# A change to a kernel

A Trainium2 kernel in raw Bass. Each change is traced through the code before it is run; then its result is given, and at the end why.

## The inputs

From the reference program:

~~~python
D_MODEL = 1024
BATCH = 1
SEQ = 256
DEPTH = 2
HEAD_DIM = 64
NSA_HEADS = 8
NSA_KV_HEADS = 2
NSA_GROUP = NSA_HEADS // NSA_KV_HEADS
MOBA_HEADS = 8
MIX_WIDTH = (NSA_HEADS + MOBA_HEADS) * HEAD_DIM
ROT_DIM = HEAD_DIM // 4
ROPE_THETA = 500000.0
CMP_LEN = 32
CMP_STRIDE = 16
CMP_HIDDEN = 256
SLC_BLOCK = 64
SLC_TOPN = 16
WINDOW = 512
MOBA_BLOCK = 256
MOBA_TOPK = 3
Q_BLOCK = 128
SLC_CHUNK = 128
MOBA_CHUNK = 32
D_FF = 2816
EPS = 1e-6
NEG = -1e30
FORCE_BONUS = 1e4
NSA_Q_COLS = NSA_HEADS * HEAD_DIM
NSA_KV_COLS = 3 * 2 * NSA_KV_HEADS * HEAD_DIM
NSA_GATE_COLS = NSA_HEADS * 3
MOBA_COLS = 3 * MOBA_HEADS * HEAD_DIM
IN_COLS = NSA_Q_COLS + NSA_KV_COLS + NSA_GATE_COLS + MOBA_COLS
A_HEADS = 8
IDX_HEADS = 4
IDX_DIM = 64
TOPK_MAX = 256
B_HEADS = 4
B_VDIM = 2 * HEAD_DIM
D_A = A_HEADS * HEAD_DIM
D_B = B_HEADS * B_VDIM
FFN_HIDDEN = -(-8 * D_MODEL // (3 * 256)) * 256
ROPE_THETA_2 = 10000.0
DENSE_Q_BLOCK = 128
SPARSE_Q_BLOCK = 32
POS_OFFSET_MAX = 4096
def setup_inputs(seed=0):
    out = dict(first_inputs(seed))
    for name, value in second_inputs(seed + 1).items():
        if name != "x":
            out[name + "_2"] = value
    return out
def setup_inputs(seed=0):
    import zlib
    import numpy as np
    out = dict(_drawn_inputs(seed))
    spreads = {}
    factors = {'pos_ck': 4.485,
     'norm_ffn2': 2.704,
     'a_q_norm_2': 8.0,
     'a_k_norm_2': 8.0,
     'idx_k_norm_2': 3.909,
     'b_q_norm_2': 6.398,
     'b_k_norm_2': 6.788,
     'b_subln_2': 3.718,
     'ffn_norm_2': 2.725}
    for name, (base, spread) in spreads.items():
        noise = np.random.default_rng([zlib.crc32(name.encode()), seed]).standard_normal(out[name].shape)
        drawn = base * np.exp(spread * noise) if base else spread * noise
        out[name] = __import__('jax').numpy.asarray(drawn.astype(out[name].dtype))
    for name, factor in factors.items():
        out[name] = (out[name] * factor).astype(out[name].dtype)
    return out
~~~

## The kernel

This version passes the check below. Parts that the changes do not touch are left out, as marked.

~~~python
import math
from contextlib import ExitStack
import concourse.bass as bass
from concourse import mybir
import numpy as np
ALU = mybir.AluOpType
ACT = mybir.ActivationFunctionType
AX = mybir.AxisListType
F32 = mybir.dt.float32
F32R = mybir.dt.float32r
I32 = mybir.dt.int32
P = 128
SEQ = 256
TT_ = SEQ // P
DM = 1024
# ... lines 16 to 18 left out
DH = 64
DEPTH = 2
EPS = 1e-6
NEG = -1e30
TAKEN = -3e38
# ... lines 24 to 26 left out
WIN1 = [(0, 512), (512, 512), (1024, 280), (1304, 512), (1816, 512), (2328, 512)]
WIN2 = [(0, 512), (512, 512), (1024, 512), (1536, 324), (1860, 512), (2372, 512), (2884, 512)] + \
# ... lines 29 to 32 left out
U_UP, U_DOWN, U_OUT = 2 * FT, FT, 4
P1_FFN1 = 0
P1_WIN = P1_FFN1 + U_UP + U_DOWN
P1_CK = P1_WIN + 2 * len(WIN1)
P1_OUT = P1_CK + 4
P1_FFN2 = P1_OUT + U_OUT
U1 = P1_FFN2 + U_UP + U_DOWN
P2_WIN = 0
P2_UPA = P2_WIN + 2 * len(WIN2)
P2_UPB = P2_UPA + 2
P2_OUT = P2_UPB + 2
P2_FFN = P2_OUT + U_OUT
# ... lines 45 to 55 left out
        self.l, self.units, self.base, self.base_slots, self.before = l, units, base_units, base_slots, before
# ... lines 57 to 69 left out
def build(nc, I, out):
    L = DEPTH
    with ExitStack() as ctx:
        def sb(name, shape, dt=F32):
            return ctx.enter_context(nc.sbuf_tensor(name, shape, dt))
        def sem(name):
            return ctx.enter_context(nc.semaphore(name))
# ... lines 77 to 80 left out
        xn = sb("xn", [P, 2, DM])
        aT_hi = sb("aT_hi", [P, KC, SEQ], F32R)
        aT_lo = sb("aT_lo", [P, KC, SEQ], F32R)
        att = sb("att", [P, 2304])
        ident = sb("ident", [P, P])
        causal = sb("causal", [P, 384])
# ... lines 87 to 89 left out
        gain_cols = sb("gain_cols", [P, 80])
        gain_l = sb("gain_l", [P, 3, KC])
# ... lines 92 to 105 stand in the diff
        with ExitStack() as r:
            def rb(name, shape, dt=F32):
                return r.enter_context(nc.sbuf_tensor(name, shape, dt))
            proj1 = rb("proj1", [P, 2, IN1])
            tt1 = rb("tt1", [P, 18, SEQ])
# ... lines 111 to 130 left out
        gates1 = sb("gates1", [P, 2, 24])
# ... lines 132 to 137 left out
        row_gain = rg[:, :, :, :, :].rearrange("p a b c d -> p (a b c d)")[:, 0:DM]
        ms = sb("ms", [P, 66])
        lam = sb("lam", [P, 3])
        iw = sb("iw", [P, 2, 4])
        m8 = sb("m8", [P, 2, 8])
        twice1 = tt1[:, 10:14, :].rearrange("p a n -> p (a n)").rearrange("p (i k e d) -> p i k e d", i=2, k=4, e=2)
# ... lines 144 to 151 stand in the diff
        h1 = att[0:30, 480:992].rearrange("p (k n) -> p k n", k=2)
        flat = att[:, 992:992 + 960].rearrange("p (k c g n) -> p k c g n", k=2, c=16, g=2)
        ps = ctx.enter_context(nc.psum_tensor("ps", [P, 8, 512], F32))
# ... lines 155 to 162 left out
        x_stored = sem("x_stored")
        consts_ready = sem("consts_ready")
        gains_T = sem("gains_T")
        gains_ready = sem("gains_ready")
        x_ready = sem("x_ready")
# ... lines 168 to 173 stand in the diff
        stage_ready = sem("stage_ready")
        silu_done = sem("silu_done")
        g_ready = sem("g_ready")
# ... lines 177 to 180 left out
        proj_act = sem("proj_act")
        proj_dve = sem("proj_dve")
# ... lines 183 to 185 left out
        tj_act = sem("tj_act")
        tj_dve = sem("tj_dve")
# ... lines 188 to 206 left out
        scores_done = sem("scores_done")
        scores_masked = sem("scores_masked")
        probs_ready = sem("probs_ready")
        probs_T = sem("probs_T")
        pT_ready = sem("pT_ready")
        attn_done = sem("attn_done")
        attn_evac = sem("attn_evac")
# ... lines 214 to 252 left out
        ITEM1 = [0, 2, None, None, 4, 6, 8, 10, 12, 14, 16]
# ... lines 254 to 259 stand in the diff
            def load(st, p, pieces, it=0):
                sp.wait_ge(units_split, st.freed(p, it))
                assert len(pieces) == 2
                for dst, src in pieces:
                    sp.dma_start(dst, src).then_inc(loaded[p % SLOTS], 16)
# ... lines 265 to 328 left out
            with sp.Fori(0, L) as l:
# ... lines 330 to 333 left out
                for name, m in (("a_q_norm_2", 64), ("a_k_norm_2", 64), ("idx_k_norm_2", 64), ("b_q_norm_2", 64),
                                ("b_k_norm_2", 64), ("b_subln_2", 128), ("diff_lambda_2", 256), ("lam_init", 2)):
                    src = I[name][bass.ds(l, 1)]
                    if name == "diff_lambda_2":
                        src = src.rearrange("a b c -> a (b c)")
# ... lines 339 to 345 stand in the diff
                for u in range(2):
                    wide(st, l, P2_UPA + u, I["w_up_a_2"], 256 * u)
# ... lines 348 to 357 left out
        def _(pool):
            def select(ap, pattern, base, fill, op):
                nc.gpsimd.drain()
                nc.gpsimd.affine_select(out=ap, in_=ap, compare_op=op, fill=fill, base=base, pattern=pattern,
                                        channel_multiplier=1)
            nc.gpsimd.memset(ident[:, :], 0.0)
            nc.gpsimd.memset(causal[:, :], 0.0)
# ... lines 365 to 372 stand in the diff
            pool.sem_inc(consts_ready, 1)
            with pool.Fori(0, L) as l:
                pool.wait_ge(proj_act, l * len(WIN1) + 2)
                pool.wait_ge(proj_dve, l * len(WIN1) + 2)
                pool.sem_inc(wait_over, 1)
# ... lines 378 to 401 left out
        def _(act):
            def split(st, p, it=0, m=None, c=4):
# ... lines 404 to 406 left out
                src, dst = raw[:, s, :], w_hi[:, s, :]
                if m is not None:
                    src, dst = (a.rearrange("p (c n) -> p c n", c=c)[:, :, 0:m] for a in (src, dst))
                nc.scalar.activation(dst, src, ACT.Copy).then_inc(units_hi, 1)
            def norm(X):
                for i in range(2):
                    act.wait_ge(x_ready, X * 2 + (i + 1))
                    nc.scalar.activation(xn[:, i, :], x[:, i, :], ACT.Square, accum_out=ss[:, i:i + 1])
                nc.scalar.drain()
                act.sem_inc(squares, 1)
# ... lines 417 to 422 stand in the diff
                    for k in range(2):
                        o = nc.scalar.activation(aT_hi[:, 2 * b + k, :], ps[:, 4 + b, SEQ * k:SEQ * k + SEQ],
# ... lines 425 to 438 stand in the diff
                    act.wait_ge(g_T, F * FT + t + 1)
                    nc.scalar.activation(gT_hi[:, bass.ds(t * 2, 2), :],
                                         ps[:, 4 + b % 2, :].rearrange("p (c n) -> p c n", c=2), ACT.Copy)\
                        .then_inc(gT_hi_done, 1)
                for t in range(3):
                    tile(t, p0 + 2 * t, first=(t == 0))
                with act.Fori(0, 4) as it:
                    tile(it * 2 + 3, p0 + 6, it)
                    tile(it * 2 + 4, p0 + 8, it)
                keep(FT - 1, FT - 1)
                for u in range(U_DOWN - 2):
# ... lines 450 to 466 stand in the diff
                            .then_inc(proj_act, 1)
                for args in nxt:
# ... lines 469 to 492 stand in the diff
                        nc.scalar.activation(pT_sb[:, k % 2, :], ps[:, 6 + k % 2, 0:384], ACT.Copy)\
# ... lines 494 to 509 stand in the diff
                for k, dst in enumerate((kflat_hi, vflat_hi)):
                    o = nc.scalar.activation(dst[:, 0:480], att[:, 992 + 480 * k:992 + 480 * k + 480], ACT.Copy)
# ... lines 512 to 520 left out
                nc.scalar.activation(cex, csc, ACT.Exp, scale=DH ** -0.5).then_inc(c_exp, 1)
                for i in range(2):
                    act.wait_ge(c_T, l * 4 + 2 * i + 1)
                    nc.scalar.activation(pcT[0:NCMP, 0:4, :], ps[0:NCMP, 4 + 2 * i, :]
                                         .rearrange("p (h n) -> p h n", h=4), ACT.Copy).then_inc(cT_ready, 1)
# ... lines 526 to 542 stand in the diff
                act.wait_ge(rope_arg, n + 1)
                nc.scalar.activation(cs2[:, n, :, :], att[:, 64 * n:64 * n + 64].rearrange("p (i f) -> p i f", i=2),
# ... lines 545 to 556 stand in the diff
                act.wait_ge(proj_dve, l * 11 + (12 + 11))
                sq = att[:, 0:2048].rearrange("p (i n) -> p i n", i=2)
                nc.scalar.activation(sq, proj2[:, :, 0:1024], ACT.Square).then_inc(head_sq, 1)
                act.wait_ge(head_sq_used, l * 2 + 1)
                nc.scalar.activation(sq, proj2[:, :, 1860:2884], ACT.Square).then_inc(head_sq, 1)
                for i in range(2):
                    nc.scalar.activation(att[:, 2048 + 64 * i:2112 + 64 * i], proj2[:, i, 1792:1856], ACT.Square,
                                         accum_out=ms[:, 64 + i:65 + i])
                nc.scalar.drain()
                act.sem_inc(head_sq, 1)
                act.wait_ge(head_ms, l + 1)
# ... lines 568 to 586 stand in the diff
                stage(l * 4 + 9)
                split(st, P2_OUT)
                split(st, P2_OUT + 1)
# ... lines 590 to 601 stand in the diff
            def split(st, p, it=0, m=None, c=4):
                s = p % SLOTS
                dve.wait_ge(units_hi, st.index(p, it) + 1)
                a, h, o = raw[:, s, :], w_hi[:, s, :].bitcast(F32), w_lo[:, s, :]
# ... lines 606 to 624 stand in the diff
                    for k in range(2):
                        c = 2 * b + k
                        src = ps[:, 4 + b, SEQ * k:SEQ * k + SEQ]
                        hi = aT_hi[:, c, :].bitcast(F32)
                        if gain is None:
                            o = V.tensor_tensor(aT_lo[:, c, :], src, hi, ALU.subtract)
                        else:
                            o = V.scalar_tensor_tensor(aT_lo[:, c, :], src, gain_l[:, gain, c:c + 1], hi,
                                                       ALU.mult, ALU.subtract)
                    o.then_inc(stage_ready, 1)
            def residual(st, R, p_last, scale):
                for i in range(2):
                    if i == 0:
                        dve.wait_ge(down_done, R + 1)
                    else:
                        dve.wait_ge(units_used, st.used(p_last))
                    for n in range(2):
# ... lines 642 to 655 stand in the diff
                    dve.wait_ge(gT_hi_done, F * FT + t + 1)
                    V.tensor_tensor(gT_lo[:, bass.ds(t * 2, 2), :],
                                    ps[:, 4 + b % 2, :].rearrange("p (c n) -> p c n", c=2),
                                    gT_hi[:, bass.ds(t * 2, 2), :].bitcast(F32), ALU.subtract).then_inc(gT_ready, 1)
                for t in range(3):
                    tile(t, p0 + 2 * t, first=(t == 0))
                with dve.Fori(0, 4) as it:
                    tile(it * 2 + 3, p0 + 6, it)
                    tile(it * 2 + 4, p0 + 8, it)
                keep(FT - 1, FT - 1)
                for u in range(U_DOWN - 2):
                    split(st, p0 + U_UP + 2 + u)
# ... lines 668 to 740 stand in the diff
            dve.wait_ge(setup_loaded, 16 * 11)
# ... lines 742 to 744 left out
            dve.sem_inc(x_ready, 2)
            with dve.Fori(0, L) as l:
                st = stream1(l)
# ... lines 748 to 763 stand in the diff
                T = l * TJ1
                tj(T, 1, tt1[:, 2:4, :])
                for k in range(2):
                    dve.wait_ge(tj_done, T + 2 + k + 1)
                    src = ps[:, 6 + k, :].rearrange("p (g t) -> p g t", g=2)
# ... lines 769 to 819 left out
                for i in range(2):
# ... lines 821 to 824 left out
                    V.tensor_tensor(xn[:, i, 0:512].rearrange("p (h d) -> p h d", d=DH),
                                    ps[:, 1 + i, :].rearrange("p (h d) -> p h d", d=DH),
                                    lanes(gates1[:, i, 0:24:3], DH), ALU.mult)
# ... lines 828 to 846 stand in the diff
            MAGIC = 12582912.0
# ... lines 848 to 872 left out
            with dve.Fori(0, L) as l:
                st = stream2(l)
# ... lines 875 to 881 stand in the diff
                dve.wait_ge(params2_loaded, (l + 1) * 128)
# ... lines 883 to 890 left out
                V.drain()
# ... lines 892 to 898 stand in the diff
                V.tensor_tensor(lam[:, 2:3], lam[:, 2:3], par2[:, 704:705], ALU.subtract)
# ... lines 900 to 934 left out
                dve.sem_inc(rot_ready, 1)
                rotate(1860, 8, [rg[:, 3, k] for k in range(4)], msB[:, :, 0:8])
# ... lines 937 to 949 stand in the diff
# ... lines 950 to 952 left out
# ... lines 953 to 959 stand in the diff
                for p in range(2):
                    split(st, P2_UPB + p)
# ... lines 962 to 968 stand in the diff
# ... lines 969 to 998 left out
                for i in range(2):
                    gb = proj2[:, i, GATES2 + DM:GATES2 + 2 * DM]
                    V.tensor_tensor(xn[:, i, :], xn[:, i, :], gb, ALU.add).then_inc(xn_ready, 1)
                stage(l * 4 + 10)
# ... lines 1003 to 1013 stand in the diff
            def three(o, ah, al, wh, wl, start, stop):
                M(o, ah, wh, start=start, stop=False)
                M(o, ah, wl, start=False, stop=False)
# ... lines 1017 to 1031 stand in the diff
                    split_ready(st, p, it)
                    if S is not None:
                        pe.wait_ge(stage_ready, S * 4 + 2 * j + 2)
# ... lines 1035 to 1093 left out
            def win(st, S, p0, W, tiles):
                for n, (c0, m) in enumerate(tiles):
                    if n >= 2:
                        pe.wait_ge(proj_act, W + n - 1)
                        pe.wait_ge(proj_dve, W + n - 1)
                    o = full_k(st, S if n == 0 else None, p0 + 2 * n, 0, 2 * (n % 2), m)
                    o.then_inc(units_used, 1)
# ... lines 1101 to 1114 left out
            def scores(qT, kT, q0, bank):
                q = slice(q0, q0 + DH)
# ... lines 1117 to 1139 stand in the diff
                            pe.wait_ge(attn_evac, J + k - 1)
# ... lines 1141 to 1145 left out
            pe.sem_inc(units_used, SLOTS)
            pe.wait_ge(consts_ready, 1)
            pe.wait_ge(setup_loaded, 16 * 11)
# ... lines 1149 to 1157 stand in the diff
                pe.wait_ge(params1_loaded, (l + 1) * 80)
                pe.sem_inc(wait_over, 1)
                nc.tensor.transpose(ps[:, 0, 0:32], pos_rows[:, :], ident[0:32, 0:32]).then_inc(pos_T, 1)
                pe.wait_ge(twice_ready, l + 1)
                T = l * TJ1
# ... lines 1163 to 1215 left out
                def free1(k):
                    if k >= 8:
                        if k % 2 == 0:
                            pe.wait_ge(tj_act, l * 5 + (k - 4) // 2)
                        else:
                            pe.wait_ge(tj_dve, l * 6 + (3 + (k - 7) // 2))
                tjobs(T, range(4, 11), TJOBS1, proj1, free1)
# ... lines 1223 to 1235 stand in the diff
                def free2(k):
                    if k == 4:
                        pe.wait_ge(tj_act, l * 5 + 11)
# ... lines 1239 to 1248 left out
                J = l * JOBS2 + JOBS1 * L
                jobs(J, 0, 8, job2, tt2, proj2)
                tjobs(T, range(6, 10), TJOBS2, proj2, lambda k: None)
# ... lines 1252 to 1266 stand in the diff
        "positions_2", "attn_norm_2", "w_in_2", "gate_bias_2", "a_q_norm_2", "a_k_norm_2", "idx_k_norm_2",
# ... lines 1268 to 1291 left out
~~~

## The check

Each version is built for the chip and then run in the instruction-level simulator with its race detector on. The run must end, and the outputs must be finite and agree with the reference within bounds. A version can fail by a data race, a semaphore race, a deadlock, NaN or inf, wrong values, a read of memory that it has not written, or a refusal by the build. The simulator fills memory that was never written with NaN and refuses most reads of bytes that still belong to an earlier tile.

## Change 1, to the kernel above

~~~diff
--- before.py
+++ after.py
@@ -92,14 +92,14 @@
         ss = sb("ss", [P, 2])
         rstd = sb("rstd", [P, 2])
         rot1 = sb("rot1", [P, 2, 16])
-        neg_max = sb("neg_max", [P, 2, 2])
+        neg_max = sb("neg_max", [P, 4, 2])
         sums = sb("sums", [P, 4, 2])
         with ExitStack() as r:
             row_rot = r.enter_context(nc.sbuf_tensor("row_rot", [P, 4, 2, 8, 8], F32))
         with ExitStack() as r:
             score = r.enter_context(nc.sbuf_tensor("score", [P, 384], F32))
         rot_end = sb("rot_end", [P, 512])
-        factor = sb("factor", [P, 2])
+        factor = sb("factor", [P, 4, 2])
         with ExitStack() as r:
             gT_hi = r.enter_context(nc.sbuf_tensor("gT_hi", [P, 2 * FT, SEQ], F32R))
             gT_lo = r.enter_context(nc.sbuf_tensor("gT_lo", [P, 2 * FT, SEQ], F32R))
@@ -144,8 +144,7 @@
         twice2 = att[:, 2048:2304].rearrange("p (i e d) -> p i e d", i=2, e=2)
         sil = att[:, 0:1024].rearrange("p (b i n) -> p b i n", b=2, i=2)
         gg = att[:, 1024:2048].rearrange("p (b i n) -> p b i n", b=2, i=2)
-        s_sb = att[:, 0:768].rearrange("p (b n) -> p b n", b=2)
-        p_sb = att[:, 768:1536].rearrange("p (b n) -> p b n", b=2)
+        p_sb = att[:, 0:1536].rearrange("p (b n) -> p b n", b=4)
         pT_sb = att[:, 1536:2304].rearrange("p (b n) -> p b n", b=2)
         csc = att[:, 0:240].rearrange("p (i h n) -> p i h n", i=2, h=8)
         cex = att[:, 240:480].rearrange("p (i h n) -> p i h n", i=2, h=8)
@@ -168,6 +167,7 @@
         squares = sem("squares")
         mean_sq = sem("mean_sq")
         roots = sem("roots")
+        rstd_ready = sem("rstd_ready")
         xn_ready = sem("xn_ready")
         stage_T = sem("stage_T")
         stage_hi = sem("stage_hi")
@@ -254,6 +254,8 @@
         TJOBS2 = [(0, 128), (256, 384), (512, 640), (768, 896), (1536, 1664), ("k", ),
                   (1860, 1988), (2116, 2244), (2372, 2500), (2628, 2756)]
         ITEM2 = [0, 2, 4, 6, 8, 10, 0, 2, 4, 6]
+        NEGATED1, NEGATED2 = (6, 9, 10), (2, 3, 8, 9)
+        S_BANKS = (4, 5, 0, 1)
         block = ctx.enter_context(nc.Block())
         @block.sync
         def _(sp):
@@ -339,7 +341,7 @@
                     sp.dma_start(par2[:, at:at + m], src.broadcast_to([P, m])).then_inc(params2_loaded, 16)
                     at += m
                 win_loads(st, l, P2_WIN, I["w_in_2"], WIN2[:2])
-                sp.wait_ge(stage_T, (l * 4 + 9) * 4)
+                sp.wait_ge(squares, l * 2 + 8)
                 sp.dma_start(xn[:, :, :].rearrange("p i n -> p (i n)"),
                              I["gate_bias_2"][bass.ds(l, 1)].broadcast_to([P, 2 * DM])).then_inc(bias_loaded, 16)
                 win_loads(st, l, P2_WIN + 4, I["w_in_2"], WIN2[2:])
@@ -365,8 +367,8 @@
             nc.gpsimd.memset(cmask[:, :, :], 0.0)
             nc.gpsimd.memset(cvalid[:, :, :], 1.0)
             select(ident[:, :], [[-1, P]], 0, 1.0, ALU.not_equal)
-            select(causal[:, 0:P], [[-1, P]], 0, NEG, ALU.is_ge)
-            select(causal[:, 2 * P:3 * P], [[-1, P]], 0, NEG, ALU.is_ge)
+            select(causal[:, 0:P], [[-1, P]], 0, -NEG, ALU.is_ge)
+            select(causal[:, 2 * P:3 * P], [[-1, P]], 0, -NEG, ALU.is_ge)
             select(cmask[:, :, :], [[P, 2], [-16, NCMP]], -31, NEG, ALU.is_ge)
             select(cvalid[:, :, :], [[P, 2], [-16, NCMP]], -31, 0.0, ALU.is_ge)
             nc.gpsimd.drain()
@@ -417,6 +419,7 @@
             def root(X):
                 act.wait_ge(mean_sq, X + 1)
                 nc.scalar.activation(rstd[:, :], ss[:, :], ACT.Sqrt).then_inc(roots, 1)
+                act.wait_ge(rstd_ready, X + 1)
             def stage(S, gain=None):
                 for b in range(4):
                     act.wait_ge(stage_T, S * 4 + (b + 1))
@@ -425,14 +428,19 @@
                                                  ACT.Copy, scale=1.0 if gain is None else
                                                  gain_l[:, gain, 2 * b + k:2 * b + k + 1])
                     o.then_inc(stage_hi, 1)
-            def ffn(st, F, p0, nxt):
+            def ffn(st, F, X, p0, nxt):
+                norm(X)
                 def tile(t, pt, it=0, first=False):
                     for j in range(2):
                         split(st, pt + 2 + j, it)
+                    if first:
+                        root(X)
                     act.wait_ge(units_used, st.used(pt + 1, it))
                     b = pt // 2 - p0 // 2
-                    nc.scalar.activation(sil[:, b % 2], ps[:, 2 * (b % 2):2 * (b % 2) + 2, 0:256], ACT.Silu)\
-                        .then_inc(silu_done, 1)
+                    for i in range(2):
+                        o = nc.scalar.activation(sil[:, b % 2, i], ps[:, 2 * (b % 2) + i, 0:256], ACT.Silu,
+                                                 scale=rstd[:, i:i + 1])
+                    o.then_inc(silu_done, 1)
                     if not first:
                         keep(t - 1, b + 1)
                 def keep(t, b):
@@ -450,17 +458,20 @@
                     split(st, p0 + U_UP + 2 + u)
                 for args in nxt:
                     split(st, *args)
-            def win(st, p0, W, tiles, nxt, gates=None):
+            def win(st, X, p0, W, tiles, nxt, gates=None):
+                norm(X)
                 units = [(p0 + 2 * n + j, 0, m) for n, (_, m) in enumerate(tiles) for j in range(2)]
                 for n, (c0, m) in enumerate(tiles):
                     for p, it, w in units[2 * n + 2:2 * n + 4]:
                         split(st, p, it, w)
+                    if n == 0:
+                        root(X)
                     if gates is None or c0 < GATES2:
                         act.wait_ge(units_used, st.used(p0 + 2 * n + 1))
                         dst, src = gates_proj(gates)[:, 0, c0:c0 + m], ps[:, 2 * (n % 2), 0:m]
                         if gates is None and n == 0:
                             dst, src = paired(dst), src.rearrange("p (g r d) -> p g r d", g=2, d=DH)
-                        nc.scalar.activation(dst, src, ACT.Copy).then_inc(proj_act, 1)
+                        nc.scalar.activation(dst, src, ACT.Copy, scale=rstd[:, 0:1]).then_inc(proj_act, 1)
                     else:
                         act.wait_ge(bias_added, gates * 4 + (n - 7 + 1))
                         nc.scalar.activation(proj2[:, :, c0:c0 + m], proj2[:, :, c0:c0 + m], ACT.Sigmoid)\
@@ -469,24 +480,22 @@
                     split(st, *args)
             def gates_proj(gates):
                 return proj1 if gates is None else proj2
-            def tj(T, k, dst):
+            def tj(T, k, dst, sign=1.0):
                 act.wait_ge(tj_done, T + k + 1)
                 nc.scalar.activation(dst, ps[:, 4 + k % 4, 0:dst.shape[1] * SEQ]
-                                     .rearrange("p (c n) -> p c n", n=SEQ), ACT.Copy).then_inc(tj_act, 1)
+                                     .rearrange("p (c n) -> p c n", n=SEQ), ACT.Copy, scale=sign).then_inc(tj_act, 1)
             def jobs(J, a, b):
-                for j in range(a, b + 1):
+                for j in range(a, b + 2):
                     if j < b:
-                        act.wait_ge(scores_masked, J + j + 1)
-                        if j >= a + 2:
-                            act.wait_ge(probs_T, J + j - 1)
+                        act.wait_ge(scores_masked, (J + j) * 2 + 2)
                         for i, (c, n) in enumerate(((0, P), (P, 2 * P))):
-                            o = nc.scalar.activation(p_sb[:, j % 2, c:c + n], s_sb[:, j % 2, c:c + n], ACT.Exp,
-                                                     bias=neg_max[:, j % 2, i:i + 1],
+                            o = nc.scalar.activation(p_sb[:, j % 4, c:c + n], p_sb[:, j % 4, c:c + n], ACT.Exp,
+                                                     bias=neg_max[:, j % 4, i:i + 1], scale=-1.0,
                                                      accum_out=sums[:, j % 4, i:i + 1])
                         nc.scalar.drain()
                         act.sem_inc(probs_ready, 1)
-                    if j > a:
-                        k = j - 1
+                    if j >= a + 2:
+                        k = j - 2
                         act.wait_ge(probs_T, J + k + 1)
                         if k >= a + 2:
                             act.wait_ge(attn_done, J + k - 1)
@@ -494,16 +503,12 @@
                             .then_inc(pT_ready, 1)
             with act.Fori(0, L) as l:
                 st = stream1(l)
-                norm(l * 3)
                 split(st, 0)
-                root(l * 3)
                 split(st, 1)
                 stage(l * 4, 0)
-                ffn(st, l * 2, P1_FFN1, [(P1_WIN, 0, 512), (P1_WIN + 1, 0, 512)])
-                norm(l * 3 + 1)
-                root(l * 3 + 1)
+                ffn(st, l * 2, l * 3, P1_FFN1, [(P1_WIN, 0, 512), (P1_WIN + 1, 0, 512)])
                 stage(l * 4 + 1, 1)
-                win(st, P1_WIN, l * 6, WIN1, [(P1_CK + k, 0, 512) for k in range(2)])
+                win(st, l * 3 + 1, P1_WIN, l * 6, WIN1, [(P1_CK + k, 0, 512) for k in range(2)])
                 T = l * TJ1
                 tj(T, 0, tt1[:, 0:2, :])
                 act.wait_ge(flat_ready, l + 1)
@@ -526,17 +531,15 @@
                     if i == 0:
                         act.wait_ge(c_out, l * 2 + 1)
                 for k in (4, 6, 8, 10):
-                    tj(T, k, tt1[:, ITEM1[k]:ITEM1[k] + 2, :])
+                    tj(T, k, tt1[:, ITEM1[k]:ITEM1[k] + 2, :], -1.0 if k in NEGATED1 else 1.0)
                 for p in range(4):
                     split(st, P1_OUT + p)
                 jobs(l * JOBS1, 0, JOBS1)
                 stage(l * 4 + 2)
-                norm(l * 3 + 2)
                 split(st, P1_FFN2)
-                root(l * 3 + 2)
                 split(st, P1_FFN2 + 1)
                 stage(l * 4 + 3, 2)
-                ffn(st, l * 2 + 1, P1_FFN2, [])
+                ffn(st, l * 2 + 1, l * 3 + 2, P1_FFN2, [])
             norm(6)
             root(6)
             for n in range(2):
@@ -545,12 +548,10 @@
                                      ACT.Sin).then_inc(rope_sin, 1)
             with act.Fori(0, L) as l:
                 st = stream2(l)
-                norm(l * 2 + 7)
                 split(st, 0)
-                root(l * 2 + 7)
                 split(st, 1)
                 stage(l * 4 + 8, 0)
-                win(st, P2_WIN, l * 11 + 12, WIN2, [(P2_UPA, ), (P2_UPA + 1, )], gates=l)
+                win(st, l * 2 + 7, P2_WIN, l * 11 + 12, WIN2, [(P2_UPA, ), (P2_UPA + 1, )], gates=l)
                 act.wait_ge(lam_sums, l + 1)
                 nc.scalar.activation(lam[:, 0:2], lam[:, 0:2], ACT.Exp).then_inc(lam_exp, 1)
                 nc.scalar.drain()
@@ -568,19 +569,19 @@
                 nc.scalar.activation(ms[:, :], ms[:, :], ACT.Sqrt).then_inc(head_root, 1)
                 T = l * TJ2 + TJ1 * L
                 for k in (0, 2, 4):
-                    tj(T, k, tt2[:, ITEM2[k]:ITEM2[k] + 2, :])
+                    tj(T, k, tt2[:, ITEM2[k]:ITEM2[k] + 2, :], -1.0 if k in NEGATED2 else 1.0)
                 for h in range(4):
                     act.wait_ge(idx_done, l * 4 + h + 1)
                     if h >= 2:
                         act.wait_ge(idx_used, l * 4 + h - 1)
-                    nc.scalar.activation(s_sb[:, h % 2, :], ps[:, 4 + h % 2, 0:384], ACT.Relu, scale=DH ** -0.5)\
+                    nc.scalar.activation(p_sb[:, h % 2, :], ps[:, 4 + h % 2, 0:384], ACT.Relu, scale=DH ** -0.5)\
                         .then_inc(idx_relu, 1)
                 for p in range(2):
                     split(st, P2_UPB + p)
                 J = l * JOBS2 + JOBS1 * L
                 jobs(J, 0, 8)
                 for k in (6, 8):
-                    tj(T, k, tt2[:, ITEM2[k]:ITEM2[k] + 2, :])
+                    tj(T, k, tt2[:, ITEM2[k]:ITEM2[k] + 2, :], -1.0 if k in NEGATED2 else 1.0)
                 jobs(J, 8, 16)
                 act.wait_ge(yb_ms, l + 1)
                 nc.scalar.activation(ms[:, 0:8], ms[:, 0:8], ACT.Sqrt).then_inc(yb_root, 1)
@@ -590,12 +591,10 @@
                 stage(l * 4 + 10)
                 for p in range(2, 4):
                     split(st, P2_OUT + p)
-                norm(l * 2 + 8)
                 split(st, P2_FFN)
-                root(l * 2 + 8)
                 split(st, P2_FFN + 1)
                 stage(l * 4 + 11, 1)
-                ffn(st, l + 4, P2_FFN, [])
+                ffn(st, l + 4, l * 2 + 8, P2_FFN, [])
         @block.vector
         def _(dve):
             V = nc.vector
@@ -606,19 +605,12 @@
                 if m is not None:
                     a, h, o = (v.rearrange("p (c n) -> p c n", c=c)[:, :, 0:m] for v in (a, h, o))
                 V.tensor_tensor(o, a, h, ALU.subtract).then_inc(units_split, 1)
-            def norm(X, gain=None):
+            def norm(X):
                 dve.wait_ge(squares, X + 1)
                 V.tensor_scalar(ss[:, :], ss[:, :], 1.0 / DM, EPS, ALU.mult, ALU.add).then_inc(mean_sq, 1)
                 dve.wait_ge(roots, X + 1)
-                V.reciprocal(rstd[:, :], rstd[:, :])
-                V.drain()
-                for i in range(2):
-                    if gain is None:
-                        V.tensor_scalar(xn[:, i, :], x[:, i, :], rstd[:, i:i + 1], None, ALU.mult)\
-                            .then_inc(xn_ready, 1)
-                    else:
-                        V.scalar_tensor_tensor(x[:, i, :], x[:, i, :], rstd[:, i:i + 1], gain, ALU.mult, ALU.mult)\
-                            .then_inc(x_ready, 1)
+                V.reciprocal(rstd[:, :], rstd[:, :]).then_inc(rstd_ready, 1)
+                V.drain()
             def stage(S, gain=None):
                 for b in range(4):
                     dve.wait_ge(stage_hi, S * 4 + (b + 1))
@@ -642,14 +634,18 @@
                         xs = x[:, i, 512 * n:512 * n + 512]
                         o = V.scalar_tensor_tensor(xs, ps[:, 2 * i + n, :], scale, xs, ALU.mult, ALU.add)
                     o.then_inc(x_ready, 1)
-            def ffn(st, F, R, p0, nxt, scale=0.5):
+            def ffn(st, F, R, X, p0, nxt, scale=0.5):
                 def tile(t, pt, it=0, first=False):
                     for j in range(2):
                         split(st, pt + 2 + j, it)
+                    if first:
+                        norm(X)
                     b = pt // 2 - p0 // 2
                     dve.wait_ge(silu_done, F * FT + t + 1)
-                    V.tensor_tensor(gg[:, b % 2], sil[:, b % 2], ps[:, 2 * (b % 2):2 * (b % 2) + 2, 256:512],
-                                    ALU.mult).then_inc(g_ready, 1)
+                    for i in range(2):
+                        o = V.scalar_tensor_tensor(gg[:, b % 2, i], ps[:, 2 * (b % 2) + i, 256:512],
+                                                   rstd[:, i:i + 1], sil[:, b % 2, i], ALU.mult, ALU.mult)
+                    o.then_inc(g_ready, 1)
                     if not first:
                         keep(t - 1, b + 1)
                 def keep(t, b):
@@ -668,73 +664,77 @@
                 for args in nxt:
                     split(st, *args)
                 residual(st, R, p0 + U_UP + U_DOWN - 1, scale)
-            def win(st, p0, W, tiles, nxt, gates=None):
+            def win(st, X, p0, W, tiles, nxt, gates=None):
                 units = [(p0 + 2 * n + j, 0, m) for n, (_, m) in enumerate(tiles) for j in range(2)]
                 for n, (c0, m) in enumerate(tiles):
                     for args in units[2 * n + 2:2 * n + 4]:
                         split(st, *args)
+                    if n == 0:
+                        norm(X)
                     dve.wait_ge(units_used, st.used(p0 + 2 * n + 1))
                     if gates is None:
                         dst, src = proj1[:, 1, c0:c0 + m], ps[:, 2 * (n % 2) + 1, 0:m]
                         if n == 0:
                             dst, src = paired(dst), src.rearrange("p (g r d) -> p g r d", g=2, d=DH)
-                        V.tensor_copy(dst, src).then_inc(proj_dve, 1)
+                        V.tensor_scalar(dst, src, rstd[:, 1:2], None, ALU.mult).then_inc(proj_dve, 1)
                     elif c0 < GATES2:
-                        V.tensor_copy(proj2[:, 1, c0:c0 + m], ps[:, 2 * (n % 2) + 1, 0:m]).then_inc(proj_dve, 1)
+                        V.tensor_scalar(proj2[:, 1, c0:c0 + m], ps[:, 2 * (n % 2) + 1, 0:m], rstd[:, 1:2], None,
+                                        ALU.mult).then_inc(proj_dve, 1)
                     else:
                         g = n - 7
                         if g == 0:
                             dve.wait_ge(bias_loaded, (gates + 1) * 16)
                         bias = xn[:, :, :].rearrange("p i n -> p (i n)")[:, 512 * g:512 * g + 512]
                         for i in range(2):
-                            o = V.tensor_tensor(proj2[:, i, c0:c0 + m], ps[:, 2 * (n % 2) + i, :], bias, ALU.add)
+                            o = V.scalar_tensor_tensor(proj2[:, i, c0:c0 + m], ps[:, 2 * (n % 2) + i, :],
+                                                       rstd[:, i:i + 1], bias, ALU.mult, ALU.add)
                         V.drain()
                         dve.sem_inc(bias_added, 1)
                         dve.sem_inc(proj_dve, 1)
                 for args in nxt:
                     split(st, *args)
-            def tj(T, k, dst):
+            def tj(T, k, dst, sign=1.0):
                 dve.wait_ge(tj_done, T + k + 1)
-                V.tensor_copy(dst, ps[:, 4 + k % 4, 0:dst.shape[1] * SEQ].rearrange("p (c n) -> p c n", n=SEQ))\
-                    .then_inc(tj_dve, 1)
+                V.tensor_scalar(dst, ps[:, 4 + k % 4, 0:dst.shape[1] * SEQ].rearrange("p (c n) -> p c n", n=SEQ),
+                                sign, None, ALU.mult).then_inc(tj_dve, 1)
             def jobs(J, a, b, job, mask, block2=False):
-                for j in range(a, b + 2):
+                for j in range(a, b + 4):
+                    V.drain()
                     if j < b:
                         dve.wait_ge(scores_done, J + j + 1)
-                        if j >= a + 2:
-                            dve.wait_ge(probs_ready, J + j - 1)
+                        if j >= a + 4:
+                            dve.wait_ge(probs_T, J + j - 3)
                         dve.sem_inc(wait_over, 1)
                         for i, (c, n) in enumerate(((0, P), (P, 2 * P))):
-                            V.tensor_tensor_reduce(out=s_sb[:, j % 2, c:c + n], in0=ps[:, 4 + j % 2, c:c + n],
-                                                   in1=mask[:, c:c + n], scale=DH ** -0.5, scalar=-3.0e38,
-                                                   op0=ALU.add, op1=ALU.max, accum_out=neg_max[:, j % 2, i:i + 1])
-                        V.drain()
-                        V.tensor_scalar(neg_max[:, j % 2, :], neg_max[:, j % 2, :], -1.0, None, ALU.mult)\
-                            .then_inc(scores_masked, 1)
-                    if j >= a + 2:
-                        k = j - 2
+                            V.tensor_tensor_reduce(out=p_sb[:, j % 4, c:c + n], in0=ps[:, S_BANKS[j % 4], c:c + n],
+                                                   in1=mask[:, c:c + n], scale=DH ** -0.5, scalar=3.0e38,
+                                                   op0=ALU.add, op1=ALU.min, accum_out=neg_max[:, j % 4, i:i + 1])\
+                                .then_inc(scores_masked, 1)
+                    if a <= j - 2 < b:
+                        dve.wait_ge(probs_ready, J + j - 1)
+                        V.reciprocal(factor[:, (j - 2) % 4, :], sums[:, (j - 2) % 4, :])
+                    if a <= j - 3 < b:
+                        gate = job(j - 3)[6]
+                        f = factor[:, (j - 3) % 4, :]
+                        if not block2 and gate is not None:
+                            V.tensor_tensor(f, f, gates1[:, :, gate], ALU.mult)
+                        if block2 and gate == 1:
+                            V.tensor_scalar(f, f, lam[:, 2:3], None, ALU.mult)
+                    if j >= a + 4:
+                        k = j - 4
                         _, _, _, _, m, o0, gate = job(k)
                         dve.wait_ge(attn_done, J + k + 1)
-                        V.reciprocal(factor[:, :], sums[:, k % 4, :])
-                        V.drain()
-                        add = False
-                        if not block2 and gate is not None:
-                            V.tensor_tensor(factor[:, :], factor[:, :], gates1[:, :, gate], ALU.mult)
-                            V.drain()
-                            add = True
-                        if block2 and gate == 1:
-                            V.tensor_scalar(factor[:, :], factor[:, :], lam[:, 2:3], None, ALU.mult)
-                            V.drain()
-                            add = True
+                        add = gate == 1 if block2 else gate is not None
                         for i in range(2):
                             o = xn[:, i, o0:o0 + m]
                             src = ps[:, 2 + k % 2, P * i:P * i + m]
+                            f = factor[:, k % 4, i:i + 1]
                             if add:
-                                V.scalar_tensor_tensor(o, src, factor[:, i:i + 1], o, ALU.mult, ALU.add)
+                                q = V.scalar_tensor_tensor(o, src, f, o, ALU.mult, ALU.add)
                             else:
-                                V.tensor_scalar(o, src, factor[:, i:i + 1], None, ALU.mult)
-                        V.drain()
-                        dve.sem_inc(attn_evac, 1)
+                                q = V.tensor_scalar(o, src, f, None, ALU.mult)
+                        q.then_inc(attn_evac, 1)
+                V.drain()
             dve.sem_inc(units_split, SLOTS)
             dve.sem_inc(par_free, 1)
             dve.sem_inc(c_evac, 1)
@@ -748,16 +748,14 @@
                 for k in range(3):
                     V.tensor_copy(gain_l[:, k, :], gain_cols[:, bass.ds(l * KC + 16 * k, KC)])
                 V.drain()
-                norm(l * 3)
                 split(st, 0)
                 split(st, 1)
                 stage(l * 4, 0)
-                ffn(st, l * 2, l * 3, P1_FFN1, [(P1_WIN, 0, 512), (P1_WIN + 1, 0, 512)])
-                norm(l * 3 + 1)
+                ffn(st, l * 2, l * 3, l * 3, P1_FFN1, [(P1_WIN, 0, 512), (P1_WIN + 1, 0, 512)])
                 stage(l * 4 + 1, 1)
                 for t in (kflat_hi, kflat_lo, vflat_hi, vflat_lo):
                     V.memset(t[:, 480:578].bitcast(F32), 0.0)
-                win(st, P1_WIN, l * 6, WIN1, [(P1_CK, 0, 512), (P1_CK + 1, 0, 512)])
+                win(st, l * 3 + 1, P1_WIN, l * 6, WIN1, [(P1_CK, 0, 512), (P1_CK + 1, 0, 512)])
                 dve.wait_ge(pos_T, l + 1)
                 V.tensor_copy(posT[:, :], ps[:, 0, 0:32])
                 V.drain()
@@ -828,19 +826,21 @@
                     V.drain()
                     dve.sem_inc(c_evac, 1)
                 for k in (5, 7, 9):
-                    tj(T, k, tt1[:, ITEM1[k]:ITEM1[k] + 2, :])
+                    tj(T, k, tt1[:, ITEM1[k]:ITEM1[k] + 2, :], -1.0 if k in NEGATED1 else 1.0)
                 for p in range(4):
                     split(st, P1_OUT + p)
                 jobs(l * JOBS1, 0, JOBS1, job1, causal)
                 dve.sem_inc(xn_ready, 2)
                 stage(l * 4 + 2)
                 residual(st, l * 3 + 1, P1_OUT + U_OUT - 1, 1.0)
-                norm(l * 3 + 2)
                 split(st, P1_FFN2)
                 split(st, P1_FFN2 + 1)
                 stage(l * 4 + 3, 2)
-                ffn(st, l * 2 + 1, l * 3 + 2, P1_FFN2, [])
-            norm(6, gain=row_gain)
+                ffn(st, l * 2 + 1, l * 3 + 2, l * 3 + 2, P1_FFN2, [])
+            norm(6)
+            for i in range(2):
+                V.scalar_tensor_tensor(x[:, i, :], x[:, i, :], rstd[:, i:i + 1], row_gain, ALU.mult, ALU.mult)\
+                    .then_inc(x_ready, 1)
             C1 = 6.28125
             C2 = float(np.float32(np.round((2 * math.pi - C1) * 2.0 ** 19) / 2.0 ** 19))
             C3 = float(np.float32(2 * math.pi - C1 - C2))
@@ -875,7 +875,6 @@
                 for k in range(2):
                     V.tensor_copy(gain_l[:, k, :], gain_cols[:, bass.ds(l * KC + 48 + 16 * k, KC)])
                 V.drain()
-                norm(l * 2 + 7)
                 split(st, 0)
                 split(st, 1)
                 stage(l * 4 + 8, 0)
@@ -892,7 +891,7 @@
                 V.tensor_reduce(lam[:, 0:2], score[:, 0:128].rearrange("p (a d) -> p a d", a=2), AX.X, ALU.add)\
                     .then_inc(lam_sums, 1)
                 V.tensor_scalar(par2[:, 320:448], par2[:, 320:448], par2[:, 705:706], None, ALU.mult)
-                win(st, P2_WIN, l * 11 + 12, WIN2, [(P2_UPA, ), (P2_UPA + 1, )], gates=l)
+                win(st, l * 2 + 7, P2_WIN, l * 11 + 12, WIN2, [(P2_UPA, ), (P2_UPA + 1, )], gates=l)
                 dve.wait_ge(lam_exp, l + 1)
                 V.tensor_tensor(lam[:, 2:3], lam[:, 1:2], lam[:, 0:1], ALU.subtract)
                 V.drain()
@@ -937,13 +936,14 @@
                 rotate(2372, 8, [rg[:, 4, k] for k in range(4)], msB[:, :, 8:16])
                 T = l * TJ2 + TJ1 * L
                 tj(T, 1, tt2[:, 2:4, :])
-                tj(T, 3, tt2[:, 6:8, :])
+                tj(T, 3, tt2[:, 6:8, :], -1.0)
                 tj(T, 5, tt2[:, 10:11, :])
                 for h in range(4):
                     dve.wait_ge(idx_relu, l * 4 + h + 1)
                     for i, (c, n) in enumerate(((0, P), (P, 2 * P))):
-                        V.scalar_tensor_tensor(score[:, c:c + n], s_sb[:, h % 2, c:c + n], iw[:, i, h:h + 1],
-                                               (causal if h == 0 else score)[:, c:c + n], ALU.mult, ALU.add)
+                        V.scalar_tensor_tensor(score[:, c:c + n], p_sb[:, h % 2, c:c + n], iw[:, i, h:h + 1],
+                                               (causal if h == 0 else score)[:, c:c + n], ALU.mult,
+                                               ALU.subtract if h == 0 else ALU.add)
                     V.drain()
                     dve.sem_inc(idx_used, 1)
                 for _ in range(8):
@@ -953,7 +953,7 @@
                     for i, (c, n) in enumerate(((0, P), (P, 2 * P))):
                         V.match_replace(score[:, c:c + n], m8[:, i, :], score[:, c:c + n], TAKEN)
                     V.drain()
-                V.tensor_scalar(score[:, :], score[:, :], TAKEN, NEG, ALU.not_equal, ALU.mult)
+                V.tensor_scalar(score[:, :], score[:, :], TAKEN, -NEG, ALU.not_equal, ALU.mult)
                 V.drain()
                 V.tensor_tensor(score[:, :], score[:, :], causal[:, :], ALU.add)
                 V.drain()
@@ -962,7 +962,7 @@
                 J = l * JOBS2 + JOBS1 * L
                 jobs(J, 0, 8, job2, score, True)
                 for k in (7, 9):
-                    tj(T, k, tt2[:, ITEM2[k]:ITEM2[k] + 2, :])
+                    tj(T, k, tt2[:, ITEM2[k]:ITEM2[k] + 2, :], -1.0 if k in NEGATED2 else 1.0)
                 jobs(J, 8, 16, job2, causal, True)
                 yb = xn[:, :, 512:1024].rearrange("p i (h d) -> p i h d", d=P)
                 sq = att[:, 0:1024].rearrange("p (i h d) -> p i h d", i=2, d=P)
@@ -1003,11 +1003,10 @@
                 for p in range(2, 4):
                     split(st, P2_OUT + p)
                 residual(st, l * 2 + 6, P2_OUT + U_OUT - 1, 1.0)
-                norm(l * 2 + 8)
                 split(st, P2_FFN)
                 split(st, P2_FFN + 1)
                 stage(l * 4 + 11, 1)
-                ffn(st, l + 4, l * 2 + 7, P2_FFN, [], scale=1.0)
+                ffn(st, l + 4, l * 2 + 7, l * 2 + 8, P2_FFN, [], scale=1.0)
         @block.tensor
         def _(pe):
             M = nc.tensor.matmul
@@ -1017,15 +1016,16 @@
                 return M(o, al, wh, start=False, stop=stop)
             def split_ready(st, p, it=0):
                 pe.wait_ge(units_split, st.index(p, it) + (1 + SLOTS))
-            def stage(S):
-                pe.wait_ge(xn_ready, S * 2 + 2)
-                for b in range(4):
-                    for k in range(2):
-                        for i in range(2):
+            def stage(src, ready, n):
+                for i in range(2):
+                    pe.wait_ge(ready, n * 2 + (i + 1))
+                    for b in range(4):
+                        for k in range(2):
                             c = 2 * b + k
                             o = nc.tensor.transpose(ps[:, 4 + b, SEQ * k + P * i:SEQ * k + P * i + P],
-                                                    xn[:, i, P * c:P * c + P], ident[:, :])
-                    o.then_inc(stage_T, 1)
+                                                    src[:, i, P * c:P * c + P], ident[:, :])
+                        if i == 1:
+                            o.then_inc(stage_T, 1)
             def full_k(st, S, pt, it, bank, m):
                 for j in range(2):
                     p = pt + j
@@ -1117,23 +1117,23 @@
                 M(ps[:, bank, 0:P], qT[q, 0:P], kT[q, 0:P], start=True, stop=True)
                 return M(ps[:, bank, P:3 * P], qT[q, P:2 * P], kT[q, :], start=True, stop=True)
             def jobs(J, a, b, job, items, src):
-                for j in range(a, b + 2):
+                for j in range(a, b + 3):
                     if j < b:
                         q0, qi, ki, v0, m, o0, _ = job(j)
-                        if j >= a + 2:
-                            pe.wait_ge(scores_masked, J + j - 1)
-                        scores(items[:, qi, :], items[:, ki, :], q0, 4 + j % 2).then_inc(scores_done, 1)
-                    if a <= j - 1 < b:
-                        k = j - 1
+                        if j >= a + 4:
+                            pe.wait_ge(scores_masked, (J + j) * 2 - 6)
+                        scores(items[:, qi, :], items[:, ki, :], q0, S_BANKS[j % 4]).then_inc(scores_done, 1)
+                    if a <= j - 2 < b:
+                        k = j - 2
                         pe.wait_ge(probs_ready, J + k + 1)
                         if k >= a + 2:
                             pe.wait_ge(pT_ready, J + k - 1)
                         for s in range(3):
-                            o = nc.tensor.transpose(ps[:, 6 + k % 2, P * s:P * s + P], p_sb[:, k % 2, P * s:P * s + P],
+                            o = nc.tensor.transpose(ps[:, 6 + k % 2, P * s:P * s + P], p_sb[:, k % 4, P * s:P * s + P],
                                                     ident[:, :])
                         o.then_inc(probs_T, 1)
-                    if j >= a + 2:
-                        k = j - 2
+                    if j >= a + 3:
+                        k = j - 3
                         _, _, _, v0, m, _, _ = job(k)
                         pe.wait_ge(pT_ready, J + k + 1)
                         if k >= a + 2:
@@ -1149,9 +1149,9 @@
             nc.tensor.transpose(ps[:, 0, 0:80], gain_rows[:, :], ident[0:80, 0:80]).then_inc(gains_T, 1)
             with pe.Fori(0, L) as l:
                 st = stream1(l)
-                stage(l * 4)
+                stage(x, x_ready, l * 3)
                 ffn(st, l * 2, l * 4, P1_FFN1)
-                stage(l * 4 + 1)
+                stage(x, x_ready, l * 3 + 1)
                 win(st, l * 4 + 1, P1_WIN, l * 6, WIN1)
                 pe.wait_ge(proj_act, l * 6 + 6)
                 pe.wait_ge(proj_dve, l * 6 + 6)
@@ -1223,13 +1223,13 @@
                 pe.wait_ge(tj_act, l * 5 + 5)
                 pe.wait_ge(tj_dve, l * 6 + 6)
                 jobs(l * JOBS1, 0, JOBS1, job1, tt1, proj1)
-                stage(l * 4 + 2)
+                stage(xn, xn_ready, l)
                 out_proj(st, l * 4 + 2, P1_OUT)
-                stage(l * 4 + 3)
+                stage(x, x_ready, l * 3 + 2)
                 ffn(st, l * 2 + 1, l * 4 + 3, P1_FFN2)
             with pe.Fori(0, L) as l:
                 st = stream2(l)
-                stage(l * 4 + 8)
+                stage(x, x_ready, l * 2 + 7)
                 win(st, l * 4 + 8, P2_WIN, l * 11 + 12, WIN2)
                 T = l * TJ2 + TJ1 * L
                 pe.wait_ge(rot_ready, l + L + 1)
@@ -1252,15 +1252,15 @@
                 pe.wait_ge(tj_act, l * 5 + 15)
                 pe.wait_ge(tj_dve, l * 5 + 17)
                 jobs(J, 8, 16, job2, tt2, proj2)
-                stage(l * 4 + 9)
+                stage(xn, xn_ready, l * 2 + 2)
                 pe.wait_ge(stage_ready, (l * 4 + 9) * 4 + 4)
                 for u in range(2):
                     wide(st, P2_UPA + u, u, u == 1, aT_hi, aT_lo, 2 * u).then_inc(units_used, 1)
                 for u in range(2):
                     wide(st, P2_UPB + u, u, u == 1, aT_hi, aT_lo, 4 + 2 * u, bank=4).then_inc(units_used, 1)
-                stage(l * 4 + 10)
+                stage(xn, xn_ready, l * 2 + 3)
                 out_proj(st, l * 4 + 10, P2_OUT)
-                stage(l * 4 + 11)
+                stage(x, x_ready, l * 2 + 8)
                 ffn(st, l + 4, l * 4 + 11, P2_FFN)
 _INS = ["x", "norm_ffn1", "w_ffn1_gate", "w_ffn1_up", "w_ffn1_down", "norm_mix", "w_in", "pos_ck", "w_ck1", "w_ck2",
         "pos_cv", "w_cv1", "w_cv2", "w_out", "norm_ffn2", "w_ffn2_gate", "w_ffn2_up", "w_ffn2_down", "norm_final",
~~~

### Trace

1. The hunks in order.
- Buffers: `neg_max` becomes [P,4,2] and `factor` [P,4,2]; `s_sb` goes; `p_sb` takes att 0:1536 as four 384-wide slots. Growth is tens of bytes per partition.
- New semaphore `rstd_ready`; new `NEGATED1`, `NEGATED2`, `S_BANKS = (4, 5, 0, 1)`.
- SP: the bias load into `xn` waits on `squares`, not `stage_T`.
- Pool: `causal` is filled with +1e30.
- ACT: `root` waits `rstd_ready`; `norm`/`root` move into `ffn` and `win`; evacuations take `scale=rstd`; `tj` takes a sign; `jobs` is deepened and its exp runs in place.
- DVE: `norm` no longer writes `xn` and moves into `ffn`/`win`; `rstd` is applied on evacuation; `jobs` is deepened; index-score signs change; the final norm is written out.
- PE: `stage(src, ready, n)` transposes raw `x` on `x_ready`, or `xn` on `xn_ready`; `jobs` is deepened.

2. Is deferring `rstd` correct? Rows of x are tokens, gains lie along the model dimension and are still applied in `aT`. Output bank `2*(n%2)+i` holds token tile i on its partitions, so `rstd[:, i:i+1]` is the right factor. FFN gives silu(r·gate)·(up·r), and the gates r·ps + bias. The values agree. The new DVE operands are one PSUM tensor, an SBUF scalar and at most one SBUF tensor, which is within the Trainium skill's limit of one PSUM tensor input for a VectorE instruction.

3. Do the counts still match? `x_ready`: 2 at setup, then 2 per residual, so X=0..6 in phase 1; the final norm adds 2 for X=7. PE waits `n*2+i+1` with n = 3l, 3l+1, 3l+2, 2l+7, 2l+8, which match. `xn_ready` loses the norm increments: two per l in phase 1 (PE n = l), so phase 2 starts at 4; PE n=2 and 3 wait up to 6 and 8. The gate sum gives two per l; the other two lie in left-out lines, and the old counts imply them. `squares` after X = 2l+7 is 2l+8, the SP wait. `rstd_ready` is incremented once per X, with X = 0..10.

4. The `rstd` handshake: ACT sqrt increments `roots`, DVE runs `V.reciprocal(...).then_inc(rstd_ready, 1)` then drains, and ACT waits before using it as scale. ACT splits units 2 and 3 before `root`, DVE splits them before `norm`; no cycle arises.

5. Signs. Phase 2: k=2,3 are columns 512..1023 and k=8,9 are 2372..2883, the keys of the two attentions; k=4,5, the index pair, keep +1. Where the mask is 0, p = −s·scale, min gives −max, and exp(−p + neg_max) = exp(s − max). Masked entries give 0. The index score is relu·w − causal, so masked stays −1e30; the later mask uses −NEG plus causal. In phase 1 the items 8,9 and 14–17 fit the key positions; `TJOBS1` is left out, so that is not shown directly.

6. `jobs` slots. DVE trip j writes `p_sb[j%4]` after `probs_T >= J+j-3`, which is job j−4's transpose. PE reuses a score bank after `(J+j)*2-6`, equal to (J+j−4)*2+2, both reductions of job j−4. For j=4: bank 4, wait 2J+2. `factor` is written on trip k+2, scaled on k+3 and used on k+4, with `V.drain()` at each trip's head. `sums[j%4]` was read on trip j−2, before job j is released to ACT. No slot collides.

7. Deadlock in `jobs`? A middle trip j: PE scores need masked j−4; DVE trip j needs scores j, probs j−2 and attention j−4, done on PE trip j−1. That PE trip needs evacuation of j−6, done on DVE trip j−2. ACT trip j needs masked j, then transposes j−2 from PE trip j. The last trips, DVE to b+3, PE to b+2 and ACT to b+1, drain jobs b−1. The graph is acyclic.

8. Banks 0 and 1 as score banks: phase 1's compressed output in banks 1 and 2 is read by DVE before its `tj` copies, and PE waits `tj_dve`. Between the two phase 2 calls, `tjobs` rewrite banks 6, 7, 4, 5 after PE has waited `pT_ready` and `probs_ready` for job 7. Closed.

9. PE `stage(x, ...)` begins on x[:,0] while the residual still reads banks 2 and 3; it writes banks 4–7 only, and both tiles are awaited before banks 0–3 are rewritten.

10. Now the removed `norm(l * 3)` and the waits that went with it. DVE's loop head is:
`V.tensor_copy(gain_l[:, k, :], gain_cols[:, bass.ds(l * KC + 16 * k, KC)])`, `V.drain()`, formerly `norm(l * 3)`. The old norm's `mean_sq` increment followed that drain; ACT's `root(l * 3)` waited on it before `stage(l * 4, 0)`. It also raised `xn_ready`, which PE needed before `stage_T`.
What tells ACT now that `gain_l` is written? ACT's trip is `split(st, 0)`, `split(st, 1)`, `stage(l * 4, 0)`. Its stage waits only `act.wait_ge(stage_T, S * 4 + (b + 1))` and then reads `gain_l[:, gain, 2 * b + k:2 * b + k + 1]` as scale.

11. Follow `stage_T` back at l=0. PE waits `x_ready` 1 and 2. Both come from `dve.sem_inc(x_ready, 2)`, which precedes `with dve.Fori` and hence the copies. Nothing after the drain is incremented before DVE's own `split(st, 0)`, whose increment neither ACT's stage nor PE's transposes wait for. At l=1, `x_ready` 7 and 8 come from the previous trip's last residual, again before the copies.

12. Could ACT's `split` cover it? Its three wait lines are left out. It must await the load of its unit and a free slot. SP's load waits `units_split` for the slot's earlier user, which DVE split before the loop head, or for the initial `dve.sem_inc(units_split, SLOTS)`. PE's reuse count starts with `pe.sem_inc(units_used, SLOTS)`. None of these printed sources lies after the copies. A wait there on DVE's new `units_split` for unit 0 would be circular, because DVE awaits `units_hi`.

13. Phase 2 has the same hole: `gain_l` is copied from `gain_cols` at the head of the trip, `norm(l * 2 + 7)` is gone, and ACT's `stage(l * 4 + 8, 0)` depends on `x_ready` increments made earlier. The later stages (gain 1 and 2) are ordered by the semaphores of the work in between. The Trainium skill says engines run in parallel and are ordered only through semaphores.

14. Forecast. Arithmetic, slots, banks and counts hold. The fault met first is at ACT's first `stage(0, 0)`: its read of `gain_l` is unordered with DVE's `tensor_copy` into `gain_l`. Timing might let the copy land first, in which case values would be right, but the race detector looks for the missing order, which is absent on every schedule. A data race is expected.

Verdict before the run: it fails with a data race (chance of passing: 7 in 100).

### Result

The version failed with a data race.

~~~text
RaceCondition: Single-core race (core 0)
READ(gain_l) without proper synchronization with prior op WRITE(gain_l) which is DVE instruction #2, but this READ is only synchronized with DVE instructions through #1.
Prior Instruction I-3622 : DVE TensorCopy out=[dt.float32@gain_l_set:[[24, 128], [1, 8]]] in=[dt.float32@gain_cols_set:R[DVE_tmp_3627][[80, 128], [1, 8]]] 
Current Instruction I-1568 : ACT Activation wait:S[stage_T]>=R[Activation_tmp_1565] out=[dt.float32r@aT_hi_set:[[2048, 128], [1, 256]]] in=[dt.float32@ps_set+2048:[[4096, 128], [1, 256]], 0, dt.float32@gain_l_set:[[24, 128], [1, 1]], 0] func=ActivationFunctionType.Copy 
~~~

## Trying a fix

Steps 10 to 13 found this fault: ACT's `stage_T` wait precedes its `gain_l` read, and no increment after DVE's `TensorCopy` reaches it. A repair must supply that edge; phase 2 has the same gap. A counted signal after each `V.drain()` leaves `norm` deferred.

~~~diff
--- before.py
+++ after.py
@@ -164,4 +164,5 @@
         gains_T = sem("gains_T")
         gains_ready = sem("gains_ready")
+        gain_set = sem("gain_set")
         x_ready = sem("x_ready")
         squares = sem("squares")
@@ -506,4 +507,5 @@
                 split(st, 0)
                 split(st, 1)
+                act.wait_ge(gain_set, l + 1)
                 stage(l * 4, 0)
                 ffn(st, l * 2, l * 3, P1_FFN1, [(P1_WIN, 0, 512), (P1_WIN + 1, 0, 512)])
@@ -551,4 +553,5 @@
                 split(st, 0)
                 split(st, 1)
+                act.wait_ge(gain_set, l + L + 1)
                 stage(l * 4 + 8, 0)
                 win(st, l * 2 + 7, P2_WIN, l * 11 + 12, WIN2, [(P2_UPA, ), (P2_UPA + 1, )], gates=l)
@@ -749,4 +752,5 @@
                     V.tensor_copy(gain_l[:, k, :], gain_cols[:, bass.ds(l * KC + 16 * k, KC)])
                 V.drain()
+                dve.sem_inc(gain_set, 1)
                 split(st, 0)
                 split(st, 1)
@@ -876,4 +880,5 @@
                     V.tensor_copy(gain_l[:, k, :], gain_cols[:, bass.ds(l * KC + 48 + 16 * k, KC)])
                 V.drain()
+                dve.sem_inc(gain_set, 1)
                 split(st, 0)
                 split(st, 1)
~~~

DVE raises `gain_set` once per trip, to 1 and 2 in phase 1 and 3 and 4 in phase 2, matching ACT's waits. The copies precede every DVE wait on that trip's splits, so no cycle arises. The next increment follows DVE's `stage_hi` waits, hence ACT's wait. The remaining risk is a fault hidden behind this first one, in the deeper `jobs` or in left-out uses of `causal` or the key signs. Chance of passing: 77 in 100.

The patched version passed the check.

The run confirms that the patched version has no race or deadlock that the check finds, and that its outputs agree with the reference; it was not run on a chip. The patch cures the fault: ACT now waits for the gains in both phases. It takes back no part of the change. The phase 2 hunk was not tested alone, so the run does not prove the need for it.

## Why change 1 failed

In the passing kernel `norm(l * 3)` protected the read: its `mean_sq` increment came after the drain that follows the copies, and ACT's `root(l * 3)` waited on it before `stage(l * 4, 0)`. The deciding rule, from the code and the Trainium skill, is that engines run in parallel and only semaphores order them. A chip could therefore scale by stale or unwritten gains; how often is not run.

The trace in hindsight. The forecast was right, and steps 10 and 11 decided it. Recounting finds two slips, both in step 12, and neither touches the forecast. The three left-out lines cannot all be waits, since `s`, which the next line uses, must be set there. A wait on unit 0's `units_split` would be circular inside `split(st, 0)` but not inside `split(st, 1)`, which runs after unit 0's `units_hi` increment, so that argument alone did not exclude it. Step 12 rested on left-out lines of ACT's `split`; the failing run settles that nothing there covers the read. Step 13's second site, phase 2, is not named by the message, but the patched version adds a wait there too. Step 5's phase 1 key positions rested on the unprinted `TJOBS1`; the patched version keeps those signs and passes, which supports them in the simulator.

To carry over. When a block such as a norm is moved later or deleted, list every write or read before it whose conflicting access on another engine was ordered only by its semaphores, and trace the waits that remain before that access back to an increment that follows the earlier one.
